# Attention: row maxima transposed on TensorE before their store, and output and sum stores deferred to the next batch

A Trainium2 kernel in Tile, reviewed for correctness before it was run.

## The reference

~~~python
import jax, jax.numpy as jnp
from jax import lax
import numpy as np
D_MODEL = 1024
BATCH = 1
SEQ = 2048
DEPTH = 2
CTX_LEN = 256
GRID_W = 64
Q_BLOCK = 128
ROPE_THETA = 10000.0
EPS = 1e-6
MLA_HEADS = 6
MLA_Q_RANK = 256
MLA_KV_RANK = 128
MLA_NOPE = 64
MLA_ROPE = 32
MLA_V = 64
MLA_WIDTH = MLA_HEADS * MLA_V
GQA_HEADS = 6
GQA_KV_HEADS = 2
GQA_HEAD_DIM = 64
GQA_WIDTH = GQA_HEADS * GQA_HEAD_DIM
CONV_CH = 256
CONV_K = 31
MIX_WIDTH = MLA_WIDTH + GQA_WIDTH + CONV_CH
L_MLA_KV = 0
L_MLA_KR = L_MLA_KV + MLA_KV_RANK
L_GQA_K = L_MLA_KR + MLA_ROPE
L_GQA_V = L_GQA_K + GQA_KV_HEADS * GQA_HEAD_DIM
KV_COLS = L_GQA_V + GQA_KV_HEADS * GQA_HEAD_DIM
OFF_MLA_Q = 0
OFF_KV = OFF_MLA_Q + MLA_Q_RANK
OFF_GQA_Q = OFF_KV + KV_COLS
OFF_CONV = OFF_GQA_Q + GQA_WIDTH
OFF_GATE = OFF_CONV + 2 * CONV_CH
IN_COLS = OFF_GATE + MIX_WIDTH
kernel_name = "hybrid_mla_gqa_conformer_dit"
def rms_norm(x, g):
    xf = x.astype(jnp.float32)
    y = xf * lax.rsqrt(jnp.mean(xf * xf, axis=-1, keepdims=True) + EPS)
    return (y * g.astype(jnp.float32)).astype(x.dtype)
def layer_norm(x, g, b):
    xf = x.astype(jnp.float32)
    mu = jnp.mean(xf, axis=-1, keepdims=True)
    var = jnp.mean(jnp.square(xf - mu), axis=-1, keepdims=True)
    y = (xf - mu) * lax.rsqrt(var + EPS) * g.astype(jnp.float32) + b.astype(jnp.float32)
    return y.astype(x.dtype)
def rope_1d(x, pos):
    half = x.shape[-1] // 2
    freqs = ROPE_THETA ** (-jnp.arange(half, dtype=jnp.float32) / half)
    ang = pos.astype(jnp.float32)[:, None] * freqs[None, :]
    cos = jnp.cos(ang)[None, :, None, :]
    sin = jnp.sin(ang)[None, :, None, :]
    xf = x.astype(jnp.float32)
    x1, x2 = xf[..., :half], xf[..., half:]
    return jnp.concatenate([x1 * cos - x2 * sin, x1 * sin + x2 * cos], axis=-1).astype(x.dtype)
def axial_rope(x, row, col):
    r = x.shape[-1] // 2
    return jnp.concatenate([rope_1d(x[..., :r], row), rope_1d(x[..., r:], col)], axis=-1)
def block_attention(q, k, v):
    B, S, H, D = q.shape
    G = k.shape[2]
    R = H // G
    Dv = v.shape[-1]
    scale = D ** -0.5
    nblk = S // Q_BLOCK
    qb = q.reshape(B, nblk, Q_BLOCK, G, R, D).transpose(1, 0, 2, 3, 4, 5)
    def one_block(qi):
        s = jnp.einsum('bqgrd,bkgd->bgrqk', qi, k).astype(jnp.float32) * scale
        p = jax.nn.softmax(s, axis=-1).astype(v.dtype)
        return jnp.einsum('bgrqk,bkgv->bqgrv', p, v)
    o = lax.map(one_block, qb)
    return o.transpose(1, 0, 2, 3, 4, 5).reshape(B, S, H * Dv)
def mla_query(p, q_norm, w_uq, row, col):
    B, T = p.shape[:2]
    cq = rms_norm(p[..., OFF_MLA_Q:OFF_MLA_Q + MLA_Q_RANK], q_norm)
    q = (cq @ w_uq).reshape(B, T, MLA_HEADS, MLA_NOPE + MLA_ROPE)
    if row is not None:
        q = jnp.concatenate([q[..., :MLA_NOPE], axial_rope(q[..., MLA_NOPE:], row, col)], axis=-1)
    return q
def mla_keys_values(pkv, kv_norm, w_ukv, row, col):
    B, T = pkv.shape[:2]
    ckv = rms_norm(pkv[..., L_MLA_KV:L_MLA_KR], kv_norm)
    kv = (ckv @ w_ukv).reshape(B, T, MLA_HEADS, MLA_NOPE + MLA_V)
    k_nope, v = kv[..., :MLA_NOPE], kv[..., MLA_NOPE:]
    k_rope = pkv[..., L_MLA_KR:L_GQA_K][:, :, None, :]
    if row is not None:
        k_rope = axial_rope(k_rope, row, col)
    k_rope = jnp.broadcast_to(k_rope, (B, T, MLA_HEADS, MLA_ROPE))
    return jnp.concatenate([k_nope, k_rope], axis=-1), v
def gqa_query(p, q_norm, row, col):
    B, T = p.shape[:2]
    q = rms_norm(p[..., OFF_GQA_Q:OFF_CONV].reshape(B, T, GQA_HEADS, GQA_HEAD_DIM), q_norm)
    if row is not None:
        q = axial_rope(q, row, col)
    return q
def gqa_keys_values(pkv, k_norm, row, col):
    B, T = pkv.shape[:2]
    k = rms_norm(pkv[..., L_GQA_K:L_GQA_V].reshape(B, T, GQA_KV_HEADS, GQA_HEAD_DIM), k_norm)
    if row is not None:
        k = axial_rope(k, row, col)
    v = pkv[..., L_GQA_V:KV_COLS].reshape(B, T, GQA_KV_HEADS, GQA_HEAD_DIM)
    return k, v
def conformer_conv(u, dw_w, dw_b, ln_w, ln_b, pw_w, pw_b):
    a, g = jnp.split(u, 2, axis=-1)
    y = a * jax.nn.sigmoid(g)
    y = lax.conv_general_dilated(
        y, dw_w[:, None, :], window_strides=(1,),
        padding=((CONV_K // 2, CONV_K // 2),),
        dimension_numbers=('NWC', 'WIO', 'NWC'),
        feature_group_count=CONV_CH) + dw_b
    y = jax.nn.silu(layer_norm(y, ln_w, ln_b))
    return y @ pw_w + pw_b
def hybrid_layer(x, ctx, c, c_ctx, row, col, last,
                 norm_w, w_mod, b_mod, w_in, mla_q_norm, mla_w_uq, mla_kv_norm, mla_w_ukv,
                 gqa_q_norm, gqa_k_norm, conv_dw_w, conv_dw_b, conv_ln_w, conv_ln_b,
                 conv_pw_w, conv_pw_b, w_out):
    shift, scale, gate = jnp.split(jax.nn.silu(c) @ w_mod + b_mod, 3, axis=-1)
    shift_c, scale_c, gate_c = jnp.split(jax.nn.silu(c_ctx) @ w_mod + b_mod, 3, axis=-1)
    h = rms_norm(x, norm_w) * (1.0 + scale[:, None, :]) + shift[:, None, :]
    hc = rms_norm(ctx, norm_w) * (1.0 + scale_c) + shift_c
    p = h @ w_in
    if last:
        pc_kv = hc @ w_in[:, OFF_KV:OFF_GQA_Q]
    else:
        pc = hc @ w_in
        pc_kv = pc[..., OFF_KV:OFF_GQA_Q]
    p_kv = p[..., OFF_KV:OFF_GQA_Q]
    k_mla_c, v_mla_c = mla_keys_values(pc_kv, mla_kv_norm, mla_w_ukv, None, None)
    k_gqa_c, v_gqa_c = gqa_keys_values(pc_kv, gqa_k_norm, None, None)
    k_mla, v_mla = mla_keys_values(p_kv, mla_kv_norm, mla_w_ukv, row, col)
    q_mla = mla_query(p, mla_q_norm, mla_w_uq, row, col)
    o_mla = block_attention(q_mla, jnp.concatenate([k_mla, k_mla_c], axis=1),
                            jnp.concatenate([v_mla, v_mla_c], axis=1))
    k_gqa, v_gqa = gqa_keys_values(p_kv, gqa_k_norm, row, col)
    q_gqa = gqa_query(p, gqa_q_norm, row, col)
    o_gqa = block_attention(q_gqa, jnp.concatenate([k_gqa, k_gqa_c], axis=1),
                            jnp.concatenate([v_gqa, v_gqa_c], axis=1))
    o_conv = conformer_conv(p[..., OFF_CONV:OFF_GATE], conv_dw_w, conv_dw_b,
                            conv_ln_w, conv_ln_b, conv_pw_w, conv_pw_b)
    y = jnp.concatenate([o_mla, o_gqa, o_conv], axis=-1) * jax.nn.silu(p[..., OFF_GATE:])
    x_new = x + gate[:, None, :] * (y @ w_out)
    if last:
        return x_new, ctx
    oc_mla = block_attention(mla_query(pc, mla_q_norm, mla_w_uq, None, None), k_mla_c, v_mla_c)
    oc_gqa = block_attention(gqa_query(pc, gqa_q_norm, None, None), k_gqa_c, v_gqa_c)
    oc_conv = conformer_conv(pc[..., OFF_CONV:OFF_GATE], conv_dw_w, conv_dw_b,
                             conv_ln_w, conv_ln_b, conv_pw_w, conv_pw_b)
    yc = jnp.concatenate([oc_mla, oc_gqa, oc_conv], axis=-1) * jax.nn.silu(pc[..., OFF_GATE:])
    ctx_new = ctx + gate_c * (yc @ w_out)
    return x_new, ctx_new
def setup_inputs(seed: int = 0) -> dict:
    key = jax.random.key(seed)
    ks = jax.random.split(key, 24)
    f32 = jnp.float32
    nrm = lambda k, shape, s: jax.random.normal(k, shape, f32) * s
    L, D = DEPTH, D_MODEL
    return {
        'x': nrm(ks[0], (BATCH, SEQ, D), 1.0),
        'c': nrm(ks[1], (BATCH, D), 1.0),
        'ctx': nrm(ks[2], (BATCH, CTX_LEN, D), 1.0),
        'c_ctx': nrm(ks[3], (D,), 1.0),
        'norm_w': 1.0 + nrm(ks[4], (L, D), 0.05),
        'w_mod': nrm(ks[5], (L, D, 3 * D), 0.5 * D ** -0.5),
        'b_mod': nrm(ks[6], (L, 3 * D), 0.02),
        'w_in': nrm(ks[7], (L, D, IN_COLS), D ** -0.5),
        'mla_q_norm': 1.0 + nrm(ks[8], (L, MLA_Q_RANK), 0.05),
        'mla_w_uq': nrm(ks[9], (L, MLA_Q_RANK, MLA_HEADS * (MLA_NOPE + MLA_ROPE)), MLA_Q_RANK ** -0.5),
        'mla_kv_norm': 1.0 + nrm(ks[10], (L, MLA_KV_RANK), 0.05),
        'mla_w_ukv': nrm(ks[11], (L, MLA_KV_RANK, MLA_HEADS * (MLA_NOPE + MLA_V)), MLA_KV_RANK ** -0.5),
        'gqa_q_norm': 1.0 + nrm(ks[12], (L, GQA_HEAD_DIM), 0.05),
        'gqa_k_norm': 1.0 + nrm(ks[13], (L, GQA_HEAD_DIM), 0.05),
        'conv_dw_w': nrm(ks[14], (L, CONV_K, CONV_CH), CONV_K ** -0.5),
        'conv_dw_b': nrm(ks[15], (L, CONV_CH), 0.02),
        'conv_ln_w': 1.0 + nrm(ks[16], (L, CONV_CH), 0.05),
        'conv_ln_b': nrm(ks[17], (L, CONV_CH), 0.02),
        'conv_pw_w': nrm(ks[18], (L, CONV_CH, CONV_CH), CONV_CH ** -0.5),
        'conv_pw_b': nrm(ks[19], (L, CONV_CH), 0.02),
        'w_out': nrm(ks[20], (L, MIX_WIDTH, D), MIX_WIDTH ** -0.5),
        'final_norm_w': 1.0 + nrm(ks[21], (D,), 0.05),
    }
def reference(x, c, ctx, c_ctx, norm_w, w_mod, b_mod, w_in, mla_q_norm, mla_w_uq, mla_kv_norm,
              mla_w_ukv, gqa_q_norm, gqa_k_norm, conv_dw_w, conv_dw_b, conv_ln_w, conv_ln_b,
              conv_pw_w, conv_pw_b, w_out, final_norm_w):
    S = x.shape[1]
    rows = S // GRID_W
    row = jnp.repeat(jnp.arange(rows, dtype=jnp.int32), GRID_W)
    col = jnp.tile(jnp.arange(GRID_W, dtype=jnp.int32), rows)
    for l in range(DEPTH):
        x, ctx = hybrid_layer(
            x, ctx, c, c_ctx, row, col, l == DEPTH - 1,
            norm_w[l], w_mod[l], b_mod[l], w_in[l], mla_q_norm[l], mla_w_uq[l],
            mla_kv_norm[l], mla_w_ukv[l], gqa_q_norm[l], gqa_k_norm[l],
            conv_dw_w[l], conv_dw_b[l], conv_ln_w[l], conv_ln_b[l],
            conv_pw_w[l], conv_pw_b[l], w_out[l])
    return rms_norm(x, final_norm_w)
_drawn_inputs = setup_inputs
def setup_inputs(seed=0):
    import zlib
    import numpy as np
    out = dict(_drawn_inputs(seed))
    spreads = {}
    factors = {'ctx': 8.0,
     'c_ctx': 7.48,
     'norm_w': 8.0,
     'b_mod': 6.087,
     'mla_q_norm': 8.0,
     'mla_w_uq': 4.122,
     'mla_kv_norm': 8.0,
     'gqa_q_norm': 8.0,
     'gqa_k_norm': 8.0,
     'conv_dw_b': 8.0,
     'conv_ln_w': 8.0,
     'conv_ln_b': 8.0,
     'conv_pw_b': 8.0}
    for name, (base, spread) in spreads.items():
        noise = np.random.default_rng([zlib.crc32(name.encode()), seed]).standard_normal(out[name].shape)
        drawn = base * np.exp(spread * noise) if base else spread * noise
        out[name] = __import__('jax').numpy.asarray(drawn.astype(out[name].dtype))
    for name, factor in factors.items():
        out[name] = (out[name] * factor).astype(out[name].dtype)
    return out
~~~

## The kernel before

This version passed the check below.

Parts that the change does not touch are left out, as marked.

~~~python
from collections import defaultdict
from contextlib import ExitStack
from types import SimpleNamespace
import concourse.bass as bass
import concourse.tile as tile
from concourse import mybir
from concourse._compat import with_exitstack
F32 = mybir.dt.float32
F32R = mybir.dt.float32r
AF = mybir.ActivationFunctionType
ALU = mybir.AluOpType
AX = mybir.AxisListType
PSUM = bass.MemoryType.PSUM
DRAM = bass.MemoryType.DRAM
SEQ, NCTX, D, DEPTH = 2048, 256, 1024, 2
NTOK = SEQ + NCTX
NT = NTOK // 128
NK = NTOK // 2
NQ = 5
CH = [(0, 512), (512, 512), (1024, 512), (1536, 512), (2048, 256)]
EPS = 1e-6
KD = D // 128
MH, GH = 6, 6
MQ = 96
KCONV = 31
HALO = KCONV // 2
NPAR = 3 * KD + DEPTH * (24 + KD + 2 + 3 + 2 * KCONV + 8)
NSIDE = 7
NSLOT = 16
NSLOTR = 7
CLIM = 3000
# ... lines 32 to 35 left out
AFTW = True
NMM = 2
LANES, LANES_P = 2, 3
TILES = ["a0", "g0", "a1", "g1", "ckv", "gk", "gv", "gate0", "kr", "ql0", "ql1", "gq0", "gate1", "gate2", "gq1",
         "gate3", "gq2", "gate4", "gate5", "gate6", "gate7"]
CTX_LAST = ("ckv", "kr", "gk", "gv")
FULL = [t for t in TILES if t != "kr"]
HEADS = list(range(MH, MH + GH)) + list(range(MH))
INF = float("inf")
MARGIN = 1000.0
# ... lines 46 to 50 left out
class Clock:
    COST = {"ACT": (100, 0.832), "DVE": (70, 1.042), "POOL": (150, 2.105)}
    SEM = 250
    LAG = {("ACT", "PE"): 300, ("DVE", "PE"): 280, ("POOL", "PE"): 230, ("PE", "ACT"): 197, ("DVE", "ACT"): 135,
           ("POOL", "ACT"): 100, ("ACT", "ACT"): 148, ("ACT", "DVE"): 150, ("PE", "DVE"): 196, ("DVE", "DVE"): 134,
           ("POOL", "DVE"): 130, ("ACT", "POOL"): 175, ("DVE", "POOL"): 155, ("POOL", "POOL"): 102}
    OWN_TABLE, TABLE_LOAD = (AF.Exp, AF.Silu, AF.Sigmoid, AF.Abs_reciprocal_sqrt), 1300
# ... lines 58 to 95 left out
    def issue(self, eng, op, kw):
# ... lines 97 to 119 left out
        self.note(eng, outs, ins, end)
    def dma(self, out, in_):
        start = max(self.t["SP"], self.readable(in_), self.writable(out))
        self.t["SP"] = start
# ... lines 124 to 159 left out
class Sched:
# ... lines 161 to 167 left out
    def load(self, out, in_):
        self.clock.pending[key(out)] += 1
        self.loads.append((out, in_, None))
    def store(self, out, in_, done=None):
        self.clock.pending[key(out)] += 1
        self.stores.append((out, in_, done))
# ... lines 174 to 206 left out
    def poll(self):
# ... lines 208 to 218 left out
        return moved
    def run(self, until=None):
        c = self.clock
        while not until() if until else self.tasks or self.loads or self.stores:
# ... lines 223 to 236 left out
def hybrid_dit(ctx: ExitStack, tc: tile.TileContext, I: dict, out: bass.AP):
    nc = tc.nc
    clk = Clock()
    V, A, G, T = (Engine(clk, n, e) for n, e in
                  (("DVE", nc.vector), ("ACT", nc.scalar), ("POOL", nc.gpsimd), ("PE", nc.tensor)))
    S = nc.sync
    ctx.enter_context(tc.manual_schedule())
    const = ctx.enter_context(tc.tile_pool(name="const", bufs=1))
    dram = ctx.enter_context(tc.tile_pool(name="dram", bufs=1, space=DRAM))
    ident = const.tile([128, 128], F32, name="ident")
    S.dma_start(out=ident, in_=I["ident"])
    ones_f = const.tile([128, 128], F32, name="ones_f")
    nc.vector.memset(ones_f, 1.0)
    ones_r = r32(ones_f)
    blk = const.tile([128, 128], F32, name="blk")
# ... lines 252 to 254 left out
    eps = const.tile([128, 1], F32, name="eps")
    nc.vector.memset(eps, EPS)
    big = [const.tile([128, 2, KD, 512], F32R, name=f"big{i}") for i in range(3)]
# ... lines 258 to 263 left out
    zm = const.tile([128, 128], F32, name="zm")
# ... lines 265 to 268 left out
    qs = [[const.tile([128, 512], F32R, name=f"q{s}{i}") for s in "hl"] for i in range(NQ)]
    qd0 = const.tile([128, 512], F32R, name="qd0")
# ... lines 271 to 274 left out
    wraw = Slots(clk, [const.tile([128, KD, 128], F32, name=f"wraw{i}") for i in range(2)])
    wset = [[const.tile([128, KD, 128], F32R, name=f"w{s}{i}") for s in "hl"] for i in range(2)]
# ... lines 277 to 286 left out
    lent = [const.tile([128, 512], F32, name=f"lent{i}") for i in range(4)]
    tiny = Slots(clk, [const.tile([128, 2, 4], F32, name=f"tiny{i}") for i in range(3)])
    mods = [const.tile([128, 24, 2], F32, name=f"mod{l}") for l in range(DEPTH)]
    ascales = [const.tile([128, KD, 2], F32, name=f"ascale{l}") for l in range(DEPTH)]
    par = const.tile([128, NPAR], F32, name="par")
# ... lines 292 to 304 left out
    sc = const.tile([128, KD, 32], F32, name="sc")
# ... lines 306 to 310 left out
    for l in range(DEPTH):
        z = SimpleNamespace()
        scratch.append(z)
        def scr(name, shape):
            return dram.tile(shape, F32, name=f"{name}_{l}")
# ... lines 316 to 333 left out
    def kv_parts(z, kv):
# ... lines 335 to 338 left out
        else:
            r = slice(kv * 64, kv * 64 + 64)
            hi, lo, src = z.gk[0, r, :], z.gk[1, r, :], z.vg[:, :, kv, :]
        def tiles(ap):
# ... lines 343 to 357 left out
    def q_parts(z, u, q):
        h, c = u
        W = CH[c][1]
# ... lines 361 to 373 left out
    def m_parts(u, q, row):
        W = CH[u[1]][1]
        return [(q[3][e:e + 1, 0:W].bitcast(F32), row.unsqueeze(0)) for e in (32, 96)]
    def projections(l):
        first, end = l == 0, l == DEPTH
        last = l == DEPTH - 1
        prev = None if first else scratch[l - 1]
        z = None if end else scratch[l]
        sch = Sched(clk, S)
        load, store = sch.load, sch.store
        done = set()
        at_item = [0]
        open_ = [True]
        def after(what):
            return lambda: 0.0 if what in done else INF
# ... lines 389 to 411 left out
        def colsum(ps, mat, s):
            yield late(ps, s)
            T.matmul(out=ps, lhsT=mat, rhs=s, start=True, stop=True)
        ochunks = [] if first else chunks_of(l - 1)
        ogroups = [] if first else [[0], [1, 2], ochunks[3:]]
# ... lines 417 to 422 left out
        n_out = len(items)
        if not end:
            for cs in ([0, 1, 4], [2, 3]):
                ids = []
                for nm in TILES:
                    wsrc.append(("i", nm))
                    ids.append(len(wsrc) - 1)
                for q in [ids[0:2]] + [[i] for i in ids[2:-2]] + [ids[-2:]]:
                    for c in cs:
                        for i in q:
                            if not (last and c == 4 and wsrc[i][1] not in CTX_LAST):
                                items.append((i, c, "i", wsrc[i][1]))
        w_last, x_first, x_last = {}, {}, {}
# ... lines 436 to 439 left out
        def w_loads():
            yield after("w_mod" if first else "S2")
            for j, (kind, what) in enumerate(wsrc):
                raw = yield from wraw.take()
                if kind == "o":
                    load(raw, I["w_out"][l - 1, what])
                elif what == "kr":
                    load(raw[:, :, 0:32], I["w_kr"][l])
                else:
# ... lines 449 to 475 left out
        for k in order:
            p = [q for q in order if hold[q] == hold[k] and x_first[q] < x_first[k]]
            before[k] = x_last[p[-1]] if p else None
        def operand(who):
            t = big[hold[who]]
# ... lines 481 to 483 left out
        def freed(who):
            if before[who] is None:
                return after("S1") if who == ("o", 1) else None
            return after(("item", before[who]))
        def mains():
            for n, (j, c, kind, what) in enumerate(items):
                at_item[0] = n
                W = CH[c][1]
# ... lines 492 to 496 left out
                M = 64 if what == "kr" else 128
# ... lines 498 to 511 left out
            open_[0] = False
        def recip(h, c):
            n = CH[c][1] // 128
            t = (yield from tiny.take())
            load(t[:, 0, 0:n], prev.sm[c][h].rearrange("(p j) -> p j", p=128))
            yield t
            r = t[:, 0, 0:n]
# ... lines 519 to 521 left out
            done.add(("rc", h, c))
        lanes, open_lanes = [], [True]
        def y_k(c, k):
            W = CH[c][1]
# ... lines 526 to 540 left out
            else:
                load(t, prev.cv[c][k - 6])
            if not aux:
                acc = g
                if k < 6:
# ... lines 546 to 555 left out
            else:
                yield t
                acc = (yield from aux.take())[:, 0:W]
                copy(acc, t)
                if not own:
                    sb.give(t)
                if k < 6:
# ... lines 563 to 566 left out
                    sb.give(r)
                    if not own:
                        sb.give(ob)
                yield [acc, g]
# ... lines 571 to 580 left out
        def out_post(n, c, o, ps):
# ... lines 582 to 604 left out
            if o == KD - 1:
                yield sums[c]
                bank = (yield from aux.take())[:, 0:W]
                yield from colsum(bank, ones_f, sums[c])
                sb.give(sums.pop(c))
                yield from rstd(bank, D, W)
                yield bank
                if end:
                    for q, xq in enumerate(kept.pop(c)):
                        V.scalar_tensor_tensor(out=xq, in0=xq, scalar=fw[:, q:q + 1], in1=bank,
                                               op0=ALU.mult, op1=ALU.mult)
# ... lines 616 to 624 left out
        def x_part(c, k):
            t0, W = CH[c]
            if not first:
                return prev.x[c][k]
            return I["x"][k][:, t0:t0 + W] if c < 4 else I["ctx"][k]
        def stats(c, keep, start):
            t0, W = CH[c]
            yield start
            s = None
            tiles = []
            for k in range(KD):
                while len(tiles) < (KD if keep else min(k + 2, KD)) and (keep or len(tiles) <= k or sb.has(4)):
                    xk = (yield from sb.take())[:, 0:W]
                    load(xk, x_part(c, len(tiles)))
# ... lines 639 to 641 left out
                A.activation(out=sq, in_=tiles[k], func=AF.Square)
                if s is None:
                    s = sq
                else:
# ... lines 646 to 659 left out
        def x_prep(c):
# ... lines 661 to 663 left out
            if first:
                yield [after(("r", c)), after(("mod", l))]
                r = xr.pop(c)
            else:
                yield [at(max(0, x_first["i", c] - 16)), after(("xr", c))]
                r = (yield from sb.take())[:, 0:W]
                load(r, prev.r[c].to_broadcast([128, W]))
            tiles = xkeep.pop(c, None)
            if tiles is None:
                tiles = []
                lead = 2
            else:
                lead = KD
            if before["i", c] is not None:
                yield at(before["i", c] - 3)
            def fetch():
                xk = (yield from sb.take())[:, 0:W]
                load(xk, x_part(c, len(tiles)))
                tiles.append(xk)
            while len(tiles) < lead:
                yield from fetch()
            yield [freed(("i", c)), r]
# ... lines 686 to 716 left out
        def mod_part(m, part, start):
# ... lines 718 to 731 left out
            for n, (k, j) in enumerate(todo):
                while len(ws) < min(n + depth, len(todo)) and (len(ws) <= n or sb.has(HAS0 if start == 0 else 4)):
                    yield from fetch()
                yield ws[n]
# ... lines 736 to 746 left out
            for q in range(4):
                T.transpose(out=pt[:, q * n:(q + 1) * n], in_=t[0:n, q * 128:(q + 1) * 128],
                            identity=ident[0:n, 0:n])
            sb.give(t)
            yield pt
# ... lines 752 to 762 left out
        def small_weights(start):
            yield at(start)
            for q in range(2):
                t = yield from sb.take()
                r, s = t[:, 0:384], slice(384 * q, 384 * q + 384)
                load(r, I["w_ukv"][l][:, s])
                yield r
# ... lines 770 to 803 left out
        def tok(c):
            t0, W = CH[c]
            return slice(t0, t0 + W)
        def post(nm, c, ps):
            if nm == "kr":
                yield from post_kr(c, ps)
                return
            t0, W = CH[c]
            yield ps
            t = (yield from sb.take())[:, 0:W]
            if nm in ("g0", "g1"):
                i = int(nm[1])
                A.activation(out=t, in_=ps, func=AF.Sigmoid)
                mm.give(ps)
                a = a_sb.pop((i, c))
                yield t
                mul(G, t, t, a)
# ... lines 821 to 824 left out
                return
            if nm.startswith("gate"):
                A.activation(out=t, in_=ps, func=AF.Silu)
            else:
                copy(t, ps)
            mm.give(ps)
            if nm[0] == "a":
                a_sb[int(nm[1]), c] = t
            elif nm.startswith("gate"):
                save(z.gt[c][int(nm[4:])], t, t)
            elif nm == "gv":
                light.append(post_gv(c, t))
            elif nm == "ckv":
                heavy.append(post_ckv(c, t))
            elif nm == "ql0":
                ql_sb[c] = t
            elif nm == "ql1":
                heavy.append(post_ql(c, (ql_sb.pop(c), t)))
            elif nm == "gk":
                light.append(post_g(c, t, gkn, z.gk[0, :, tok(c)], z.gk[1, :, tok(c)], ("gk", c)))
            else:
                dst = z.qg[int(nm[2:]), c]
                light.append(post_g(c, t, gqs, dst[0], dst[1], ("qg", int(nm[2:]), c)))
        def post_kr(c, ps):
            W = CH[c][1]
# ... lines 850 to 877 left out
        def post_gv(c, t):
# ... lines 879 to 884 left out
            for j in range(n):
                T.transpose(out=pt[:, j * 128:(j + 1) * 128], in_=t[:, j * 128:(j + 1) * 128], identity=ident)
            sb.give(t)
            yield pt
# ... lines 889 to 892 left out
        def post_ckv(c, t):
# ... lines 894 to 917 left out
            for j in range(W // 128):
                ps = (yield from aux.take())[:, 0:384]
                v = yield from sb.take()
                js = slice(j * 128, (j + 1) * 128)
                yield from mm3(ps, [(ch[:, js], cl[:, js], uv_h, uv_l)])
                sch.add(1, v_out(ps, v, t0 // 128 + j))
# ... lines 924 to 939 left out
        def post_ql(c, ts):
# ... lines 941 to 957 left out
            for k in range(2):
# ... lines 959 to 965 left out
                hs.append((h, lo))
            mt = None
            if c < 4:
                mt = yield from sb.take()
# ... lines 970 to 982 left out
        def q_out(c, ps, h, lo, mt, hd, left):
            W = CH[c][1]
# ... lines 985 to 996 left out
            else:
                V.tensor_scalar(out=ps[0:96, :], in0=ps[0:96, :], scalar1=float(MQ) ** -0.5, scalar2=None,
                                op0=ALU.mult)
            yield from split_out(ps, h, lo, 96, W, z.qm[hd, c][0], z.qm[hd, c][1])
# ... lines 1001 to 1029 left out
        def conv_run():
            while conv_left[0]:
                yield lambda: 0.0 if convs or not conv_left[0] else INF
                if convs:
                    conv_left[0] -= 1
                    yield from conv(convs.pop(0))
        def conv(c):
            t0, W = CH[c]
# ... lines 1038 to 1110 left out
            for o in range(2):
                ps = (yield from aux.take())[:, 0:W]
                t = (yield from sb.take())[:, 0:W]
                os_ = slice(o * 128, (o + 1) * 128)
                yield from mm3(ps, [(pw_h[:, i, os_], pw_l[:, i, os_], zs[i][0], zs[i][1]) for i in range(2)])
                yield ps
# ... lines 1117 to 1120 left out
        def first_unit():
            u = HEADS[0], 0
            q4 = [*qs[0], None, qd0]
            a, b = qs[0]
            yield [after(("item", x_last["i", 4]))] + [after(("gk", c)) for c in range(len(CH))]
# ... lines 1126 to 1130 left out
            yield [a, b, kH[0], kL[0]]
            mt, nt = (yield from sb.take()), (yield from sr.take())
            mx, nm = mt[:, 0:24].rearrange("p (q e) -> p q e", e=6), nt[:, 0:4]
            todo = [(n, e, q) for n in range(3) for e in range(2) for q in range(4)]
            left = [len(todo)]
            def lane():
                while todo:
                    n, e, q = todo.pop(0)
                    o, w = n * 512, min(512, NK - n * 512)
                    ps = (yield from aux.take())[:, 0:w]
                    r = slice(64 * e, 64 * e + 64)
                    T.matmul(out=ps, lhsT=a[r, q * 128:q * 128 + 128], rhs=kH[0][r, o:o + w], start=True, stop=True)
                    yield ps
                    V.tensor_reduce(out=mx[:, q, 2 * n + e:2 * n + e + 1], in_=ps, op=ALU.max, axis=AX.X)
# ... lines 1145 to 1149 left out
            yield lambda: INF if left[0] else 0.0
            V.tensor_reduce(out=nm, in_=mx, op=ALU.max, axis=AX.X, negate=True)
            sb.give(mt)
            row = z.nm[u]
            save(row.rearrange("(j p) -> p j", p=128), nm, nt)
            yield lambda: INF if clk.pending[key(row)] else 0.0
            for o, i in m_parts(u, q4, row):
                load(o, i)
            yield [after(("ql", c)) for c in chunks_of(l)] + [after(("qg", 0, 1))]
            for o, i in q_parts(z, (HEADS[0], 1), [*qs[1], None, None]):
                load(o, i)
        def all_y(todo):
            for c, k in todo:
                yield [after("S0"), lambda: 0.0 if not lanes else INF]
                lanes.append(y_k(c, k))
        def rest_y():
            yield from all_y([(c, k) for c in ochunks[2:] for k in range(KD)])
            open_lanes[0] = False
        sb = aux = mm = sr = wn = None
        if not first:
            sb = Slots(clk, lent)
            sch.add(1, w_loads())
# ... lines 1172 to 1176 left out
            sch.slack = 3000.0
            yield SimpleNamespace(sch=sch, done=done, recip=recip)
            sch.slack = 0.0
        with ExitStack() as es:
            wk = es.enter_context(tc.tile_pool(name=f"wk{l}", bufs=1, reuse_waits="tile"))
            pb = es.enter_context(tc.tile_pool(name=f"pb{l}", bufs=1, space=PSUM, reuse_waits="tile"))
            new = [wk.tile([128, 512], F32, name=f"sb{l}_{i}") for i in range(NSLOT + (10 if end else 0))]
# ... lines 1184 to 1186 left out
            sr = Slots(clk, [] if end else [big[1][:, 1, k, :] for k in range(1, KD)]
                       + [wk.tile([128, 512], F32R, name=f"sr{l}_{i}") for i in range(NSLOTR)])
            wn = Slots(clk, [wk.tile([128, 512 + 2 * HALO], F32, name=f"wn{l}_{i}") for i in range(0 if end else 2)])
            mm = Slots(clk, [pb.tile([128, 512], F32, name=f"mm{l}_{i}") for i in range(3 if end else NMM)])
            aux = Slots(clk, [pb.tile([128, 512], F32, name=f"aux{l}_{i}") for i in range(5 if end else 8 - NMM)])
            if not end:
                sw = es.enter_context(tc.tile_pool(name=f"sw{l}", bufs=1, reuse_waits="tile"))
                p = pars[l]
                qn, kvn, gkn, dww, dwb, lnw, lnb, pwb = p.qn, p.kvn, p.gkn, p.dww, p.dwb, p.lnw, p.lnb, p.pwb
                gqs = p.gqn
                V.tensor_scalar(out=gqs, in0=p.gqn, scalar1=0.125, scalar2=None, op0=ALU.mult)
                uv_h = sw.tile([128, 384], F32R, name=f"uv_h{l}")
                uv_l = sw.tile([128, 384], F32R, name=f"uv_l{l}")
# ... lines 1200 to 1203 left out
            else:
                sch.add(2, rest_y())
                for _ in range(LANES_P):
                    sch.add(2, runner(lanes, open_lanes))
            if not end:
                if first:
                    sch.add(2, stats(0, True, None))
                    sch.add(2, mod_part(0, 0, 0))
                    sch.add(3, stats(1, KEEP1, after(("raw", 1)) if AFTW else after("w_mod")))
# ... lines 1213 to 1227 left out
            sch.run()
    def dma(out, in_):
        S.dma_start(out=out, in_=in_)
        clk.dma(out, in_)
    def attention(l, out_proj):
        z = scratch[l]
        with ExitStack() as ps_:
            pp = ps_.enter_context(tc.tile_pool(name=f"pp{l}", bufs=1, reuse_waits="tile"))
            ac = ps_.enter_context(tc.tile_pool(name=f"ac{l}", bufs=2, reuse_waits="tile"))
            mp = ps_.enter_context(tc.tile_pool(name=f"mp{l}", bufs=3, reuse_waits="tile"))
            op = ps_.enter_context(tc.tile_pool(name=f"op{l}", bufs=2, reuse_waits="tile"))
            fp = ps_.enter_context(tc.tile_pool(name=f"fp{l}", bufs=3, reuse_waits="tile"))
            cd = ps_.enter_context(tc.tile_pool(name=f"cd{l}", bufs=1, reuse_waits="tile"))
            done = out_proj.done
            p_s = ps_.enter_context(tc.tile_pool(name=f"p_s{l}", bufs=2, space=PSUM, reuse_waits="tile"))
            p_o = ps_.enter_context(tc.tile_pool(name=f"p_o{l}", bufs=1, space=PSUM, reuse_waits="tile"))
            p_m = ps_.enter_context(tc.tile_pool(name=f"p_m{l}", bufs=3, space=PSUM, reuse_waits="tile"))
            own = [pp.tile([128, 1024], F32, name=f"p{l}_{i}") for i in range(6)]
            more = [t.rearrange("p k c -> p (k c)") for t in wraw.by_name.values()]
            ring = [*own[0:3], more[0], *own[3:6], more[1]]
            def buffer(u):
                if u[0] == MH - 1 and len(ring) > 6:
                    ring[:] = [t for t in ring if any(t is a for a in own)]
                    done.add("S2")
                ring.append(ring.pop(0))
                return ring[-1]
            f = flat[1][:, 5 * NK:5 * NK + 2048]
            qc = [f[:, 512 * i:512 * i + 512] for i in range(4)] + [cd.tile([128, 512], F32R, name=f"qc{l}")]
            qd = [qd0] + [cd.tile([128, 512], F32R, name=f"qd{l}_{i}") for i in range(1, NQ)]
            for t in qd[1:]:
                nc.gpsimd.memset(t.bitcast(F32), 0.0)
            qall = [[*qs[i], qc[i], qd[i]] for i in range(NQ)]
            def kv_id(h):
                return 2 + h if h < MH else (h - MH) // 3
            def load_kv(kv):
                for o, i in kv_parts(z, kv):
                    dma(out=o, in_=i)
            units = [(h, c) for h in HEADS for c in chunks_of(l)]
            qt = {}
            def load_q(u):
                qt[u] = qall[units.index(u) % NQ]
                assert sum(t is qt[u] for t in qt.values()) == 1
                for o, i in q_parts(z, u, qt[u]):
                    dma(out=o, in_=i)
            rows_due = []
            def rows_step():
                for r in rows_due:
                    r[0] -= 1
                    h, c = u = r[1]
                    row = z.nm[h, c]
                    if r[0] == ROW_IN:
                        dma(row.rearrange("(j p) -> p j", p=128), r[2].bitcast(F32))
                    elif r[0] == 0:
                        for o, i in m_parts(u, qt[u], row):
                            dma(out=o, in_=i)
                while rows_due and rows_due[0][0] <= 0:
                    rows_due.pop(0)
            loaded = [1]
            def max_stream():
                for i, u in enumerate(units[1:], 1):
                    h, c = u
                    n = CH[c][1] // 128
                    ahead = i + 2 if c == 3 else i + 1
                    while loaded[0] < min(ahead, len(units) - 1):
                        loaded[0] += 1
                        load_q(units[loaded[0]])
                    a, _, cr, _ = qt[u]
                    k = kH[kv_id(h) % 2]
                    mx = mp.tile([128, 4, 6], F32, tag="mx", name="mx")
                    nm = mp.tile([128, 4], F32R, tag="nm", name="nm")
                    ops = [(a, k)] + ([(cr, kR)] if h < MH else [])
                    def banks():
                        return [p_m.tile([128, 512], F32, tag="m", name="m") for _ in range(2)]
                    def scores(ps, q, o, w, at=0):
                        for i, (x, y) in enumerate(ops):
                            for e in range(2):
                                r = slice(64 * e, 64 * e + 64)
                                T.matmul(out=ps[e][:, at:at + w], lhsT=x[r, q * 128:q * 128 + 128], rhs=y[r, o:o + w],
                                         start=(i == 0), stop=(i == len(ops) - 1))
                    if c < 4:
                        for q in range(n):
                            for i in range(2):
                                ps = banks()
                                scores(ps, q, i * 512, 512)
                                for e in range(2):
                                    V.tensor_reduce(out=mx[:, q, 2 * i + e:2 * i + e + 1], in_=ps[e], op=ALU.max,
                                                    axis=AX.X)
                                yield
                    ps = banks()
                    for q in range(n):
                        scores(ps, q, NK - 128, 128, q * 128)
                    for e in range(2):
                        V.tensor_reduce(out=mx[:, 0:n, 4 + e], in_=ps[e][:, 0:n * 128].rearrange("p (q k) -> p q k", k=128),
                                        op=ALU.max, axis=AX.X)
                    V.tensor_reduce(out=nm[:, 0:n], in_=mx[:, 0:n, 0 if c < 4 else 4:6], op=ALU.max, axis=AX.X,
                                    negate=True)
                    rows_due.append([ROW_IN + 1, u, nm[:, 0:n]])
                    yield
            st = {}
            def s_pair(u, j, t):
                h, c = u
                W = CH[c][1]
                a, b, cr, d = qt[u]
                hi, lo = kH[kv_id(h) % 2], kL[kv_id(h) % 2]
                ps = p_s.tile([128, 1024], F32, tag="s", name="s")
                ps = ps.rearrange("p (e w) -> p e w", e=2)[:, :, 0:W]
                ks = slice(t // 2 * 128, t // 2 * 128 + 128)
                ops = [(hi[:, ks], a, 64), (hi[:, ks], b, 64), (lo[:, ks], a, 64)]
                if h < MH:
                    ops += [(kR[:, ks], cr, 64), (kS[:, ks], d, 33)]
                else:
                    ops += [(zm, d, 33)]
                for i, (x, y, n) in enumerate(ops):
                    for e in range(2):
                        r = slice(64 * e, 64 * e + n)
                        T.matmul(out=ps[:, e, :], lhsT=x[r, :], rhs=y[r, 0:W], start=(i == 0), stop=(i == len(ops) - 1))
                p = buffer(u)[:, 0:2 * W]
                A.activation(out=p.rearrange("p (e w) -> p e w", e=2), in_=ps, func=AF.Exp)
                return p
            def sums(u, j, p, N):
# ... lines 1348 to 1351 left out
                elif j == 1:
                    acc = ac.tile([128, 1024], F32, tag="acc", name="acc")
                    add(G, acc, s["acc"], p)
                    s["acc"] = acc
                elif side and j == N - 2:
                    s["p"] = p
                elif side and j == N - 1:
                    s["last"] = s.pop("p"), p, buffer(u)
                else:
                    add(G, s["acc"], s["acc"], p)
            folds = []
            def fold_step():
                while folds:
                    u = folds.pop(0)
                    W = CH[u[1]][1]
                    f = fp.tile([128, 512], F32, tag="f", name="f")[:, 0:W]
                    a = st[u]["acc"]
                    add(V, f, a[:, 0:W], a[:, W:2 * W])
                    st[u]["fold"] = f
            def pv_pair(u, j, t, N, p):
                h, c = u
                W = CH[c][1]
                v = vv[kv_id(h) % 2]
                s = st[u]
                if j == 0:
                    s["o"] = p_o.tile([128, 512], F32, tag="o", name="o")[:, 0:W]
                for e in range(2):
                    T.matmul(out=s["o"][e * 64:e * 64 + 64, :], lhsT=v[:, t + e, :], rhs=p[:, e * W:(e + 1) * W],
                             start=(j == 0), stop=(j == N - 1))
                if j == N - 1:
                    if "last" in s:
                        p0, p1, d = s.pop("last")
                        add(V, d, p0, p1)
                        add(G, s["acc"], s["acc"], d)
                    ended.append(u)
                    e1 = op.tile([128, 512], F32, tag="e1", name="e1")[:, 0:W]
                    A.activation(out=e1, in_=s["o"], func=AF.Copy)
                    r = slice((h % 2) * 64, (h % 2) * 64 + 64)
                    o = z.o[h // 2, c]
                    dma(out=o[0, r, :], in_=e1[0:64, :])
                    dma(out=o[1, r, :], in_=e1[64:128, :])
                    fin.append(u)
            fin, ended = [], []
            def finish(last=False):
                if any(u == (MH - 2, chunks_of(l)[-1]) for u in fin):
                    done.add("S1")
                while fin:
                    W = CH[fin[0][1]][1]
                    us = [u for u in fin if CH[u[1]][1] == W and "fold" in st[u]][0:2 if W == 512 else 1]
                    if not us or (W == 512 and len(us) < 2 and not last):
                        break
                    zs = p_s.tile([128, 1024], F32, tag="s", name="s")[:, 0:W]
                    for e, u in enumerate(us):
                        T.matmul(out=zs[e * 64:e * 64 + 64, :], lhsT=ones_f[:, 0:64], rhs=st[u]["fold"],
                                 start=True, stop=True)
                    P = 64 * len(us)
                    e2 = op.tile([128, 512], F32, tag="e1", name="e2")[:, 0:W]
                    A.activation(out=e2[0:P, :], in_=zs[0:P, :], func=AF.Copy)
                    for e, u in enumerate(us):
                        h, c = u
                        fin.remove(u)
                        st.pop(u)
                        dma(out=z.sm[c][h:h + 1, :], in_=e2[64 * e:64 * e + 1, :])
                        out_proj.sch.add(1, out_proj.recip(h, c))
            LAG = 1
            ROW_IN = 3
            LEAD = 16
            qt[units[0]], qt[units[1]] = qall[0:2]
            o, i = kv_parts(z, 0)[-1]
            dma(out=o, in_=i)
            stream = max_stream()
            behind = LEAD - 9
            steps = []
            for u in units:
                N = 1 if u[1] == 4 else NT // 2
                for j in range(N):
                    steps.append((u, j, (16 if u[1] == 4 else 2 * j), N))
            pend = []
            def batch(pend):
                u, j, _, N, _ = pend[0]
                if N == 1:
                    return 1
                if u[0] == MH - 1:
                    return 3
                return 5 if j == 0 else 4
            for u, j, t, N in steps:
                if u[0] == 0:
                    done.add("S0")
                rows_step()
                p = s_pair(u, j, t)
                if j == N - 1:
                    qt.pop(u)
                if u[0] == MH - 1:
                    out_proj.sch.poll()
                next(stream, None)
                if behind:
                    behind -= 1
                    next(stream)
                sums(u, j, p, N)
                pend.append((u, j, t, N, p))
                if len(pend) >= LAG + batch(pend):
                    finish()
                    if pend[0][3] > 1:
                        folds += ended
                        ended.clear()
                    for x in [pend.pop(0) for _ in range(batch(pend))]:
                        pv_pair(*x)
                    fold_step()
                out_proj.sch.poll()
                h, c = u
                if c == 0 and j == LAG + 1 and (h < MH or (h - MH) % 3 == 0):
                    if kv_id(h) < MH + 1:
                        load_kv(kv_id(h) + 1)
            while pend:
                finish()
                for x in [pend.pop(0) for _ in range(batch(pend))]:
                    pv_pair(*x)
            folds += ended
            fold_step()
            finish(True)
    stage = [projections(l) for l in range(DEPTH + 1)]
    for _ in stage[0]:
        pass
    for l in range(DEPTH):
        attention(l, next(stage[l + 1]))
        for _ in stage[l + 1]:
            pass
_OUT = (1, SEQ, D)
def _rope(n_half, pos):
    import numpy as np
    f = np.float32(10000.0) ** (-np.arange(n_half, dtype=np.float32) / np.float32(n_half))
    ang = pos.astype(np.float32)[None, :] * f.astype(np.float32)[:, None]
    return np.cos(ang).astype(np.float32), np.sin(ang).astype(np.float32)
def _arrays(inputs):
    import numpy as np
    g = {k: np.asarray(v) for k, v in inputs.items()}
    L = DEPTH
    def cols(v):
        return np.ascontiguousarray(v.reshape(L, -1, 128).transpose(0, 2, 1))
    a = {}
    a["x"] = g["x"].reshape(SEQ, D).T.reshape(KD, 128, SEQ)
    a["ctx"] = g["ctx"].reshape(NCTX, D).T.reshape(KD, 128, NCTX)
# ... lines 1494 to 1508 left out
    p2 = perm(0)
    gqn, gkn = (np.concatenate([g[n], g[n]], axis=1)[:, p2][:, :, None] for n in ("gqa_q_norm", "gqa_k_norm"))
    dww = g["conv_dw_w"].reshape(L, KCONV, 2, 128).transpose(0, 3, 2, 1).reshape(L, 128, 2 * KCONV)
    layers = [cols(g["b_mod"]), cols(g["norm_w"]), cols(g["mla_q_norm"]), cols(g["mla_kv_norm"]), gqn, gkn, dww]
# ... lines 1513 to 1520 left out
    a["w_out"] = g["w_out"].reshape(L, KD, 128, KD, 128).transpose(0, 3, 2, 1, 4)
    a["ident"] = np.eye(128, dtype=np.float32)
    row = np.repeat(np.arange(SEQ // 64), 64)
    col = np.tile(np.arange(64), SEQ // 64)
    scale = np.float32(MQ ** -0.5)
    cr, sr = _rope(8, row)
    cc, sc = _rope(8, col)
    c32 = np.concatenate([cr, cr, cc, cc])
    s32 = np.concatenate([-sr, sr, -sc, sc])
    a["ktab"] = np.concatenate([c32, s32])
    a["mtab"] = np.concatenate([np.full((64, SEQ), scale, np.float32), c32 * scale, s32 * scale])
    cr, sr = _rope(16, row)
    cc, sc = _rope(16, col)
    a["gc"] = np.concatenate([cr, cc] * 4)
    a["gs"] = np.concatenate([sr, sc, -sr, -sc] * 2)
    return {k: np.ascontiguousarray(v, dtype=np.float32) for k, v in a.items()}
def kernel(**inputs):
# ... lines 1538 to 1542 left out
    aps = {k: nc.dram_tensor(f"in_{k}", v.shape, F32, kind="ExternalInput").ap() for k, v in arrays.items()}
    o = nc.dram_tensor("out_0", (KD, 128, SEQ), F32, kind="ExternalOutput").ap()
# ... lines 1545 to 1549 left out
~~~

## The change

The negated row maxima of a unit were written to DRAM with a 4-byte scattered DMA. They are now turned on TensorE with two 64-row identity matmuls, so that the store becomes up to four contiguous 512-byte rows. The stores of attention outputs and softmax sums go into a list that is flushed at the next batch, so the DMA queue does not stand behind copies that ScalarE has not finished. The row pipeline gets two more steps, and `LEAD` goes from 16 to 17 to give the max stream more head start.

~~~diff
--- before.py
+++ after.py
@@ -1269,15 +1269,29 @@
                 assert sum(t is qt[u] for t in qt.values()) == 1
                 for o, i in q_parts(z, u, qt[u]):
                     dma(out=o, in_=i)
             rows_due = []
+            turn = mp.tile([128, 64], F32R, name="turn", bufs=1)
+            for e in (0, 64):
+                V.tensor_copy(out=turn[e:e + 64, :], in_=ident[e:e + 64, e:e + 64])
+            def turned(nm):
+                n = nm.shape[1]
+                nt = mp.tile([4, 128], F32R, tag="nt", name="nt", bufs=1)[0:n, :]
+                for e in range(2):
+                    r = slice(64 * e, 64 * e + 64)
+                    ps = p_m.tile([128, 512], F32, tag="m", name="m")[0:n, 0:64]
+                    T.matmul(out=ps, lhsT=nm[r, :], rhs=turn[r, :], start=True, stop=True)
+                    V.tensor_copy(out=nt[:, r], in_=ps)
+                return nt
             def rows_step():
                 for r in rows_due:
                     r[0] -= 1
                     h, c = u = r[1]
                     row = z.nm[h, c]
-                    if r[0] == ROW_IN:
-                        dma(row.rearrange("(j p) -> p j", p=128), r[2].bitcast(F32))
+                    if r[0] == ROW_IN + 1:
+                        r[2] = turned(r[2])
+                    elif r[0] == ROW_IN:
+                        dma(row.rearrange("(j p) -> j p", p=128), r[2].bitcast(F32))
                     elif r[0] == 0:
                         for o, i in m_parts(u, qt[u], row):
                             dma(out=o, in_=i)
                 while rows_due and rows_due[0][0] <= 0:
@@ -1320,9 +1334,9 @@
                         V.tensor_reduce(out=mx[:, 0:n, 4 + e], in_=ps[e][:, 0:n * 128].rearrange("p (q k) -> p q k", k=128),
                                         op=ALU.max, axis=AX.X)
                     V.tensor_reduce(out=nm[:, 0:n], in_=mx[:, 0:n, 0 if c < 4 else 4:6], op=ALU.max, axis=AX.X,
                                     negate=True)
-                    rows_due.append([ROW_IN + 1, u, nm[:, 0:n]])
+                    rows_due.append([ROW_IN + 3, u, nm[:, 0:n]])
                     yield
             st = {}
             def s_pair(u, j, t):
                 h, c = u
@@ -1387,12 +1401,18 @@
                     e1 = op.tile([128, 512], F32, tag="e1", name="e1")[:, 0:W]
                     A.activation(out=e1, in_=s["o"], func=AF.Copy)
                     r = slice((h % 2) * 64, (h % 2) * 64 + 64)
                     o = z.o[h // 2, c]
-                    dma(out=o[0, r, :], in_=e1[0:64, :])
-                    dma(out=o[1, r, :], in_=e1[64:128, :])
+                    later.append((o[0, r, :], e1[0:64, :], None))
+                    later.append((o[1, r, :], e1[64:128, :], None))
                     fin.append(u)
-            fin, ended = [], []
+            fin, ended, later = [], [], []
+            def stores():
+                while later:
+                    o, i, u = later.pop(0)
+                    dma(out=o, in_=i)
+                    if u:
+                        out_proj.sch.add(1, out_proj.recip(*u))
             def finish(last=False):
                 if any(u == (MH - 2, chunks_of(l)[-1]) for u in fin):
                     done.add("S1")
                 while fin:
@@ -1410,13 +1430,15 @@
                     for e, u in enumerate(us):
                         h, c = u
                         fin.remove(u)
                         st.pop(u)
-                        dma(out=z.sm[c][h:h + 1, :], in_=e2[64 * e:64 * e + 1, :])
-                        out_proj.sch.add(1, out_proj.recip(h, c))
+                        later.append((z.sm[c][h:h + 1, :], e2[64 * e:64 * e + 1, :], u))
+                    if not last:
+                        break
+                    stores()
             LAG = 1
             ROW_IN = 3
-            LEAD = 16
+            LEAD = 17
             qt[units[0]], qt[units[1]] = qall[0:2]
             o, i = kv_parts(z, 0)[-1]
             dma(out=o, in_=i)
             stream = max_stream()
@@ -1449,8 +1471,9 @@
                     next(stream)
                 sums(u, j, p, N)
                 pend.append((u, j, t, N, p))
                 if len(pend) >= LAG + batch(pend):
+                    stores()
                     finish()
                     if pend[0][3] > 1:
                         folds += ended
                         ended.clear()
@@ -1465,11 +1488,13 @@
             while pend:
                 finish()
                 for x in [pend.pop(0) for _ in range(batch(pend))]:
                     pv_pair(*x)
+                stores()
             folds += ended
             fold_step()
             finish(True)
+            stores()
     stage = [projections(l) for l in range(DEPTH + 1)]
     for _ in stage[0]:
         pass
     for l in range(DEPTH):
~~~

## The check

The check is the build for the chip, then a run in the instruction-level simulator with its race detector on. The run must end, and the outputs must be finite and agree with the reference within bounds. The ways it can end:

A. it passes
B. a data race: two accesses to the same memory (SBUF, PSUM or DRAM) that nothing orders, a PSUM bank conflict among them
C. a semaphore race: a wait that different increments can meet, or an increment or clear that is not ordered with a wait and can change what the wait sees
D. deadlock or hang: instructions wait on each other for ever, whether the build finds the cycle, the simulator stops, or the run times out
E. NaN or inf turns up in an output or on the way
F. wrong values: finite, but they differ from the reference by more than the check allows
G. a read of memory that was never written or still holds another tile's data, or an access out of bounds
H. the build refuses the kernel: no space, an operand or instruction that the hardware rules do not allow, or a check of the builder such as low-precision accumulation
I. the chip stops the program with an error

## The review, before the run

**Row-max timing (least trusted).** The row for unit u must be loaded into `qt[u][3]` by `rows_step()` no later than the step whose `s_pair(u, 0, ...)` reads it as `d`. Nothing ties the two together except step counts. Tile orders accesses as the code issues them, so a load issued too late simply becomes a write after the read.

An entry now starts at `ROW_IN + 3` = 6 and loses one per step. An append in step s gives:
- `turned` in s+2
- the store in s+3
- `m_parts` in s+6 (before the change, s+4)

Steady state: the stream does one `next` per step after `behind = LEAD - 9` = 8 extra ones. A nine-step unit starting at step S is appended in S-9 and loaded in S-3. That is safe. A context unit has N = 1 and is loaded in S-11, also safe.

Start-up: the stream begins at `units[1]`. That unit needs 4·2 + 1 = 9 `next` calls, and the last one appends. Steps 0–3 make two calls each, so the ninth call falls in step 4. Raising `LEAD` cannot move this, because the first steps already make two calls each.
- Counter values: step 5 → 5, step 6 → 4 (`turned`), step 7 → 3 (store), step 8 → 2, step 9 → 1, step 10 → 0 (load).
- Unit 0 has N = `NT // 2` = 9 and occupies steps 0–8, so unit 1 runs `s_pair` j = 0 in step 9.
- The old code loaded in step 8, one step early. The new code loads one step late.

`first_unit` does not cover this: it computes the max only for `HEADS[0], 0` and loads only `q_parts` for the second unit.

What step 9 reads is `qd[1]`, zeroed by `nc.gpsimd.memset(t.bitcast(F32), 0.0)`. It is initialised and ordered, so there is no race and no unwritten read. The first key pair of head 6, chunk 1 is therefore exponentiated with no maximum subtracted.

The inputs scale `gqa_q_norm` and `gqa_k_norm` by 8. After the norms |q|·0.125 is about 8 and |k| about 64, so scores have a standard deviation near 64. fp32 exp overflows above about 88.7, and 512×256 scores will exceed that many times. `p` holds inf, the sum is inf, and the PV matmul mixes +inf and -inf into NaN. This happens in both layers.

**Transpose.** `out[j, c] = nm[64e + c, j]`, copied to `nt[:, r]`, is the right layout for `"(j p) -> j p"`. `nm` is already F32R and the identity is exact. The two matmuls take separate `p_m` tiles. PSUM stays at 4 + 1 + 3 = 8 banks.

**`nt`, bufs=1.** For chunks 3 and 4 in consecutive steps, the older entry comes first in `rows_due`, so its store is issued before the next `turned` writes. Safe.

**`op`, bufs=2, with deferred stores.** `stores()` opens each batch. Then `finish()` makes at most one `e2`, because of `if not last: break`. A batch ends at most one unit, so it makes one `e1`. That is two live tiles for two slots. The tail calls `finish()` before `stores()`. In layer 0 only chunk 3's `e1` is pending there and chunk 3 has no fold yet, so no `e2` is made; chunk 4's `e1` makes two. Safe.

**`fp`, bufs=3.** Folds of chunks 2, 3 and 4 are held together. The delayed context fold is consumed by the next `finish()` before another fold is taken. Safe.

**recip.** It is added after its `sm` store. `later` is first-in first-out, so output stores precede the sum store of the same unit.

**Query slots.** One more step of lead still gives at most five live units, and `NQ` = 5.

**SBUF.** 768 more bytes per partition. The projection phase's visible tiles already need more than attention does. Likely fits.

Chances: A 6%, B 2%, C 1%, D 3%, E 77%, F 6%, G 2%, H 3%, I 0%.

Forecast: E

## The result

The version produced NaN or inf.

~~~text
NonfiniteError: dt.float32@s_5958_set:[[1024, 128], [1, 1024]]_acted has 11448 nonfinite elements, 8.734130859375%
~~~

## The repair

A later version passed the same check. Against the failing version:

~~~diff
--- before.py
+++ after.py
@@ -1329,19 +1329,19 @@
                                 yield
                     ps = banks()
                     for q in range(n):
                         scores(ps, q, NK - 128, 128, q * 128)
                     for e in range(2):
                         V.tensor_reduce(out=mx[:, 0:n, 4 + e], in_=ps[e][:, 0:n * 128].rearrange("p (q k) -> p q k", k=128),
                                         op=ALU.max, axis=AX.X)
                     V.tensor_reduce(out=nm[:, 0:n], in_=mx[:, 0:n, 0 if c < 4 else 4:6], op=ALU.max, axis=AX.X,
                                     negate=True)
-                    rows_due.append([ROW_IN + 3, u, nm[:, 0:n]])
+                    rows_due.append([ROW_IN + (3 if i > 1 else 2), u, nm[:, 0:n]])
                     yield
             st = {}
             def s_pair(u, j, t):
                 h, c = u
                 W = CH[c][1]
                 a, b, cr, d = qt[u]
                 hi, lo = kH[kv_id(h) % 2], kL[kv_id(h) % 2]
                 ps = p_s.tile([128, 1024], F32, tag="s", name="s")
                 ps = ps.rearrange("p (e w) -> p e w", e=2)[:, :, 0:W]
~~~

## Why

**The fault.** The change lengthens the row-maximum pipeline without giving the first streamed unit more time. `rows_due.append([ROW_IN + 3, u, nm[:, 0:n]])` starts the counter at 6 instead of 4. The new branch `if r[0] == ROW_IN + 1:` spends part of that on the transpose. The load of the row into the query operand, `for o, i in m_parts(u, qt[u], row):`, still waits for the counter to reach 0. It therefore comes six steps after the append instead of four.

**Count for `units[1]`.**
- Its generator yields 4·2 = 8 times and appends in the ninth `next`.
- With `behind = LEAD - 9` = 8, steps 0 to 3 make two calls each, so the ninth call is the first one of step 4.
- `rows_step()` stands before the stream in a step, so the counter first drops in step 5 and reaches 0 in step 10.
- Unit 0 has N = `NT // 2` = 9 and takes steps 0 to 8. `s_pair` for unit 1, j = 0, runs in step 9.

Before the change, the load fell in step 8. Raising `LEAD` to 17 does not help here, because steps 0 to 4 made two calls each with 7 extra calls as well. For the nine-step units from `units[2]` on it moves the append from S-8 to S-9, where S is the unit's first step, and the load at S-3 is in time.

**From there to the message.** In step 9, `ops += [(zm, d, 33)]` reads a `d` that holds zeros from `nc.gpsimd.memset(t.bitcast(F32), 0.0)`. The memory is written and ordered, so neither the race detector nor the read checks object. The `AF.Exp` then receives raw scores. The named tensor, `s_..._acted` with pattern `[[1024, 128], [1, 1024]]`, fits the `[128, 1024]` tile `s` of `s_pair`. The other user of that tag takes only `[:, 0:W]`, at most 512 columns.

The share fits too. With gains near 8, |q|·0.125 is about 8 and |k| about 64, so scores have a standard deviation near 64. fp32 exp overflows above about 88.7, or 1.39 deviations, which gives about 8.3 %. The tool counted 8.73 %.

**The repair.** `ROW_IN + (3 if i > 1 else 2)` gives unit 1 a counter of 5: transpose in step 5, store in step 6, load in step 9. `rows_step()` precedes `s_pair` in that step, so the read now depends on the load. This cures the fault. There is no step to spare in issue order.

The condition does not select what it appears to select. Inside the same function `for i in range(2):` reuses `i`, so every unit with `c < 4` reaches the append with `i` equal to 1 and gets 5. Only chunk 4 keeps 6. Those other main units load at S-4, which is early enough. Chunk 3 stores two steps after its append and chunk 4 transposes three steps after that same step, so the single `nt` slot remains safe.

The transpose itself, the deferred `stores()` and the `op` slots have nothing to do with the failure; the repair leaves them as they are.

**Not settled.** The message does not name the unit, trip or layer. The filling of `zm` and the body of `chunks_of` are left out, so the row layout and the chunk order are read from their use. What the non-finite values would have done further on was not run.

## On a chip

The fault would do harm on a chip as well: by the code, the load is issued after the read, so the chip too would exponentiate the first key pair of that unit with no maximum subtracted. The Trainium skill, page "ScalarE: Activation LUTs", describes fp32 evaluation with clamping of out-of-range inputs, but does not give the exact result of exp for such an input. Whether inf or a very large finite value, it would spoil the softmax of that unit; this was not run.

## The review in hindsight

The review was right, in both letter and cause. The deciding step was to leave the steady state and count the start-up: "the last one appends. Steps 0–3 make two calls each, so the ninth call falls in step 4", followed by the counter values down to "step 10 → 0 (load)" against a first read in step 9. The repair confirms the count, since one step less is enough.

It also closed the rival letters from code: the memset of `qd` ruled out an unwritten read, and issue order ruled out a race. Its estimate of a standard deviation near 64 predicts a share close to the one the tool reported.

Three statements go beyond what the run shows: "the sum is inf", "the PV matmul mixes +inf and -inf into NaN" and "This happens in both layers". The tool stopped on the activation's output, so nothing after it was observed. That did not affect the forecast.

## What to carry to other kernels

When a change adds a stage to a pipeline kept in time by step counts, recount the first unit separately, since a larger lead constant may not reach it. Where accesses are ordered as the code issues them, a load issued after its reader is no race: if the buffer was zeroed beforehand, nothing may complain until the values do. In a softmax, check what the exponent receives when the maximum is still zero. In a repair that tests a loop variable, check that no inner loop in the same function reuses its name.
